# Reworked tail of the FFN down-projection and final RMSNorm: first two output rows interleaved, last row split into sequence halves with per-half norm and store

A Trainium2 kernel in Tile, reviewed for correctness before it was run.

## The reference

~~~python
import jax, jax.numpy as jnp
from jax import lax
import numpy as np
D_MODEL = 1024
BATCH = 1
SEQ = 256
DEPTH = 2
POOL_GROUPS = 4
POOL_GROUP_DIM = 128
POOL_WIDTH = POOL_GROUPS * POOL_GROUP_DIM
POOL_WINDOWS = (2, 4, 8, 16)
LRU_HEADS = 10
LRU_HEAD_DIM = 128
LRU_WIDTH = LRU_HEADS * LRU_HEAD_DIM
CONV_WIDTH = 4
LRU_C = 8.0
D_FF = 2816
EPS = 1e-6
IN_WIDTH = POOL_WIDTH + 2 * LRU_WIDTH + 2 * D_MODEL
kernel_name = "macaron_pool_rglru_gated_hybrid"
def rmsnorm(x, g):
    xf = x.astype(jnp.float32)
    var = jnp.mean(xf * xf, axis=-1, keepdims=True)
    return (xf * lax.rsqrt(var + EPS) * g.astype(jnp.float32)).astype(x.dtype)
def swiglu_ffn(h, w_up, w_down):
    u = h @ w_up
    a, b = jnp.split(u, 2, axis=-1)
    return (jax.nn.silu(a) * b) @ w_down
def causal_pool_minus_self(u, window):
    b, s, c = u.shape
    uf = u.astype(jnp.float32)
    cs = jnp.cumsum(uf, axis=1)
    cs_pad = jnp.concatenate([jnp.zeros((b, 1, c), jnp.float32), cs], axis=1)
    prev = jnp.concatenate([jnp.zeros((b, window - 1, c), jnp.float32), cs_pad[:, : s - window + 1]], axis=1)
    count = jnp.minimum(jnp.arange(1, s + 1, dtype=jnp.float32), float(window))[None, :, None]
    return ((cs - prev) / count - uf).astype(u.dtype)
def pool_mixer(u, w_grp, b_grp, scale):
    b, s, _ = u.shape
    ug = u.reshape(b, s, POOL_GROUPS, POOL_GROUP_DIM)
    pooled = jnp.stack([causal_pool_minus_self(ug[:, :, g], POOL_WINDOWS[g]) for g in range(POOL_GROUPS)], axis=2)
    mixed = jnp.einsum('bsgc,gcd->bsgd', pooled, w_grp) + b_grp
    return mixed.reshape(b, s, POOL_WIDTH) * scale
def causal_depthwise_conv(u, w, bias):
    s = u.shape[1]
    up = jnp.pad(u, ((0, 0), (CONV_WIDTH - 1, 0), (0, 0)))
    y = sum(up[:, k:k + s] * w[k] for k in range(CONV_WIDTH))
    return y + bias
def _lru_combine(left, right):
    a_l, b_l = left
    a_r, b_r = right
    return a_l * a_r, a_r * b_l + b_r
def rg_lru(u, w_a, b_a, w_x, b_x, lam):
    b, s, _ = u.shape
    uh = u.reshape(b, s, LRU_HEADS, LRU_HEAD_DIM)
    r = jax.nn.sigmoid(jnp.einsum('bshd,hde->bshe', uh, w_a) + b_a).reshape(b, s, LRU_WIDTH)
    i = jax.nn.sigmoid(jnp.einsum('bshd,hde->bshe', uh, w_x) + b_x).reshape(b, s, LRU_WIDTH)
    log_a = -LRU_C * r.astype(jnp.float32) * jax.nn.softplus(-lam.astype(jnp.float32))
    a = jnp.exp(log_a)
    mult = jnp.sqrt(-jnp.expm1(2.0 * log_a))
    bx = mult * (i * u).astype(jnp.float32)
    _, h = lax.associative_scan(_lru_combine, (a, bx), axis=1)
    return h.astype(u.dtype)
def hybrid_mixer(h, w_in, pool_w, pool_b, pool_scale, w_pool_up, conv_w, conv_b,
                 lru_w_a, lru_b_a, lru_w_x, lru_b_x, lru_lambda, w_lru_up, w_out):
    proj = h @ w_in
    s1 = POOL_WIDTH
    s2 = s1 + LRU_WIDTH
    s3 = s2 + LRU_WIDTH
    u_pool, u_lru, u_gelu, g_logits = proj[..., :s1], proj[..., s1:s2], proj[..., s2:s3], proj[..., s3:]
    y_pool = pool_mixer(u_pool, pool_w, pool_b, pool_scale) @ w_pool_up
    v = causal_depthwise_conv(u_lru, conv_w, conv_b)
    y_lru = (rg_lru(v, lru_w_a, lru_b_a, lru_w_x, lru_b_x, lru_lambda) * jax.nn.gelu(u_gelu)) @ w_lru_up
    g = jax.nn.sigmoid(g_logits)
    g_pool, g_lru = g[..., :D_MODEL], g[..., D_MODEL:]
    return (g_pool * y_pool + g_lru * y_lru) @ w_out
def setup_inputs(seed: int = 0) -> dict:
    key = jax.random.key(seed)
    ks = jax.random.split(key, 26)
    f32 = jnp.float32
    def nrm(k, shape, fan_in):
        return jax.random.normal(k, shape, f32) * (fan_in ** -0.5)
    def gain(k, shape):
        return 1.0 + 0.02 * jax.random.normal(k, shape, f32)
    def small(k, shape):
        return 0.01 * jax.random.normal(k, shape, f32)
    L = DEPTH
    a_c = jax.random.uniform(ks[17], (L, LRU_WIDTH), f32, 0.9, 0.999)
    sig = a_c ** (1.0 / LRU_C)
    lam = jnp.log(sig) - jnp.log1p(-sig)
    return {
        "x": jax.random.normal(ks[0], (BATCH, SEQ, D_MODEL), f32),
        "norm_ffn1": gain(ks[1], (L, D_MODEL)),
        "ffn1_w_up": nrm(ks[2], (L, D_MODEL, 2 * D_FF), D_MODEL),
        "ffn1_w_down": nrm(ks[3], (L, D_FF, D_MODEL), D_FF),
        "norm_mix": gain(ks[4], (L, D_MODEL)),
        "w_in": nrm(ks[5], (L, D_MODEL, IN_WIDTH), D_MODEL),
        "pool_w": nrm(ks[6], (L, POOL_GROUPS, POOL_GROUP_DIM, POOL_GROUP_DIM), POOL_GROUP_DIM),
        "pool_b": small(ks[7], (L, POOL_GROUPS, POOL_GROUP_DIM)),
        "pool_scale": 1.0 + 0.1 * jax.random.normal(ks[8], (L, POOL_WIDTH), f32),
        "w_pool_up": nrm(ks[9], (L, POOL_WIDTH, D_MODEL), POOL_WIDTH),
        "conv_w": nrm(ks[10], (L, CONV_WIDTH, LRU_WIDTH), CONV_WIDTH),
        "conv_b": small(ks[11], (L, LRU_WIDTH)),
        "lru_w_a": nrm(ks[12], (L, LRU_HEADS, LRU_HEAD_DIM, LRU_HEAD_DIM), LRU_HEAD_DIM),
        "lru_b_a": small(ks[13], (L, LRU_HEADS, LRU_HEAD_DIM)),
        "lru_w_x": nrm(ks[14], (L, LRU_HEADS, LRU_HEAD_DIM, LRU_HEAD_DIM), LRU_HEAD_DIM),
        "lru_b_x": small(ks[15], (L, LRU_HEADS, LRU_HEAD_DIM)),
        "lru_lambda": lam,
        "w_lru_up": nrm(ks[16], (L, LRU_WIDTH, D_MODEL), LRU_WIDTH),
        "w_out": nrm(ks[18], (L, D_MODEL, D_MODEL), D_MODEL),
        "norm_ffn2": gain(ks[19], (L, D_MODEL)),
        "ffn2_w_up": nrm(ks[20], (L, D_MODEL, 2 * D_FF), D_MODEL),
        "ffn2_w_down": nrm(ks[21], (L, D_FF, D_MODEL), D_FF),
        "final_norm": gain(ks[22], (D_MODEL,)),
    }
def reference(x, norm_ffn1, ffn1_w_up, ffn1_w_down, norm_mix, w_in, pool_w, pool_b, pool_scale,
              w_pool_up, conv_w, conv_b, lru_w_a, lru_b_a, lru_w_x, lru_b_x, lru_lambda, w_lru_up,
              w_out, norm_ffn2, ffn2_w_up, ffn2_w_down, final_norm):
    for l in range(DEPTH):
        x = x + 0.5 * swiglu_ffn(rmsnorm(x, norm_ffn1[l]), ffn1_w_up[l], ffn1_w_down[l])
        x = x + hybrid_mixer(rmsnorm(x, norm_mix[l]), w_in[l], pool_w[l], pool_b[l], pool_scale[l],
                             w_pool_up[l], conv_w[l], conv_b[l], lru_w_a[l], lru_b_a[l],
                             lru_w_x[l], lru_b_x[l], lru_lambda[l], w_lru_up[l], w_out[l])
        x = x + 0.5 * swiglu_ffn(rmsnorm(x, norm_ffn2[l]), ffn2_w_up[l], ffn2_w_down[l])
    return rmsnorm(x, final_norm)
_drawn_inputs = setup_inputs
def setup_inputs(seed=0):
    import zlib
    import numpy as np
    out = dict(_drawn_inputs(seed))
    spreads = {}
    factors = {'norm_ffn1': 4.611,
     'norm_mix': 3.973,
     'pool_b': 38.33,
     'conv_b': 3.323,
     'lru_b_a': 42.157,
     'lru_b_x': 29.992,
     'norm_ffn2': 5.807,
     'final_norm': 7.96}
    for name, (base, spread) in spreads.items():
        noise = np.random.default_rng([zlib.crc32(name.encode()), seed]).standard_normal(out[name].shape)
        drawn = base * np.exp(spread * noise) if base else spread * noise
        out[name] = __import__('jax').numpy.asarray(drawn.astype(out[name].dtype))
    for name, factor in factors.items():
        out[name] = (out[name] * factor).astype(out[name].dtype)
    return out
~~~

## The kernel before

This version passed the check below.

~~~python
import heapq
from contextlib import ExitStack
import concourse.bass as bass
import concourse.tile as tile
from concourse import mybir
from concourse._compat import with_exitstack
F32 = mybir.dt.float32
F32R = mybir.dt.float32r
AF = mybir.ActivationFunctionType
ALU = mybir.AluOpType
D = 1024
S = 256
DEPTH = 2
KD = D // 128
FF = 2816
KF = FF // 128
PG = 4
WINDOWS = (2, 4, 8, 16)
PADP = 16
UW = PADP + S
NH = 10
CW = 4
EPS = 1e-6
LRU_C = 8.0
P_N1, P_NM, P_N2, P_PB, P_PS, P_CW, P_CB, P_BA, P_BX, P_LAM = 0, 8, 16, 24, 28, 32, 72, 82, 92, 102
P_LAYER = 112
P_FIN = DEPTH * P_LAYER
P_INV = P_FIN + KD
P_COLS = P_INV + 16
CHUNK = 8
HEAD = [[2, 2, 4], [4, 4], [4, 4], [4, 4]]
NRAW = 5
NSPL = 7
LINE = 16
SPARE = 64
WARM = 7
C_POOL, C_LRU, C_GELU, C_GP, C_GL = 0, 4, 14, 24, 32
LAT = 0.14
HOP = {("DVE", "DVE"): 0.12, ("ACT", "ACT"): 0.06, ("PE", "PE"): 0.0, ("DMA", "ACT"): 2.2, ("DMA", "DVE"): 2.2,
       ("ACT", "DMA"): 1.6, ("DVE", "DMA"): 1.6, ("PE", "DVE"): 0.2, ("PE", "ACT"): 0.2}
IN_ORDER = ("PE", "DMA")
LOAD = 1.3
class Op:
    __slots__ = ("eng", "dur", "fn", "deps", "succ", "seq", "left", "ready", "start", "end", "tail", "table")
    def __init__(self, eng, dur, fn, seq, table):
        self.eng, self.dur, self.fn, self.seq, self.table = eng, dur, fn, seq, table
        self.deps, self.succ = {}, []
class Buf:
    def __init__(self, plan, alloc, prev=None):
        self.t = None
        self.ops = []
        self.last, self.readers = {}, {}
        def fn():
            self.t = alloc()
        self.alloc = plan.add(None, 0.0, fn, after=prev.ops if prev else ())
class Plan:
    def __init__(self):
        self.ops = []
        self.prev = {}
    def add(self, eng, dur, fn, r=(), w=(), after=(), table=None):
        op = Op(eng, dur, fn, len(self.ops), table)
        def dep(o, kind):
            if o is op:
                return
            hop = HOP.get((o.eng, eng), LAT)
            if o.eng is None:
                hop = 0.0
            elif kind == "order" and o.eng == eng:
                hop = 0.0
            op.deps[o] = max(hop, op.deps.get(o, 0.0))
        for o in after:
            dep(o, "order")
        for b, i in r:
            dep(b.alloc, "order")
            if i in b.last:
                dep(b.last[i], "data")
        for b, i in w:
            dep(b.alloc, "order")
            if i in b.last:
                dep(b.last[i], "order")
            for o in b.readers.get(i, ()):
                dep(o, "order")
        for b, i in r:
            b.readers.setdefault(i, []).append(op)
            b.ops.append(op)
        for b, i in w:
            b.last[i] = op
            b.readers[i] = []
            b.ops.append(op)
        if eng in IN_ORDER:
            if eng in self.prev:
                op.deps.setdefault(self.prev[eng], 0.0)
            self.prev[eng] = op
        self.ops.append(op)
        return op
    def schedule(self):
        ops = self.ops
        for o in ops:
            o.left = len(o.deps)
            o.ready = 0.0
            for d, hop in o.deps.items():
                d.succ.append((o, hop))
        for o in reversed(ops):
            o.tail = o.dur + max((hop + s.tail for s, hop in o.succ), default=0.0)
        whole = max(o.tail for o in ops)
        free = {}
        table = None
        wait = {}
        def release(o):
            for s, hop in o.succ:
                s.left -= 1
                s.ready = max(s.ready, o.end + hop)
                if s.left == 0:
                    arrive(s)
        def arrive(o):
            if o.eng is None:
                o.start = o.end = o.ready
                release(o)
            else:
                wait.setdefault(o.eng, []).append(o)
        for o in ops:
            if not o.deps and o.left == 0:
                arrive(o)
        late = 0.0
        while any(wait.values()):
            e, eng = min((max(free.get(g, 0.0), min(o.ready for o in w)), g) for g, w in wait.items() if w)
            w = wait[eng]
            now = [o for o in w if o.ready <= e + 1e-9]
            def cost(o):
                return LOAD if eng == "ACT" and o.table is not None and o.table != table else 0.0
            best = max(now, key=lambda o: (o.tail, -o.seq))
            end = e + cost(best) + best.dur
            soon = [o for o in w if e < o.ready < end and o.tail > best.tail]
            if soon:
                u = max(soon, key=lambda o: (o.tail, -o.seq))
                slack_u = whole + late - u.tail - u.ready
                slack_b = whole + late - best.tail - e
                if slack_u < end - u.ready and slack_b > u.ready - e + u.dur:
                    best, e = u, u.ready
            w.remove(best)
            best.start = e
            best.end = e + cost(best) + best.dur
            if eng == "ACT" and best.table is not None:
                table = best.table
            free[eng] = best.end
            if eng == "PE":
                late = max(late, best.end + best.tail - best.dur - whole)
            release(best)
        return sorted(ops, key=lambda o: (o.start, o.seq))
def t_act(n, ptrs=0):
    return 0.094 + 0.000833 * n + 0.092 * ptrs
def t_dve(n, ptrs=0):
    return 0.068 + 0.001042 * n + 0.06 * ptrs
T_MM = 0.327
T_MM_WIDE = 0.3245
KH = KF // 2
LAYER = 2 * 3 * KF * KD + 40 * KD + PG + 2 * NH + KD * PG + KD * NH + KD * KD
NARROW = 3 * KF * KD, LAYER - 3 * KF * KD - KD * KD
class Trunk:
    def __init__(self):
        self.plan = Plan()
        self.order = []
        self.runs = []
        self.env = None
        self.group, self.sizes, self.later = [], [], []
        self.build()
    def act(self, out, in_, func, r, w, n, scale=1.0, bias=None, after=()):
        ptrs = (not isinstance(scale, float)) + (bias is not None)
        table = None if func in (AF.Copy, AF.Identity, AF.Square) else func
        if func == AF.Tanh:
            table = None
        def fn():
            kw = {}
            if bias is not None:
                kw["bias"] = bias()
            self.env.nc.scalar.activation(
                out=out(), in_=in_(), func=func, scale=scale if isinstance(scale, float) else scale(), **kw)
        return self.plan.add("ACT", t_act(n, ptrs), fn, r, w, after, table)
    def dve(self, dur, fn, r, w, after=()):
        return self.plan.add("DVE", dur, lambda: fn(self.env.nc.vector), r, w, after)
    def tt(self, out, a, b, op, r, w, n):
        return self.dve(t_dve(n), lambda v: v.tensor_tensor(out=out(), in0=a(), in1=b(), op=op), r, w)
    def stt(self, out, a, s, b, op0, op1, r, w, n):
        return self.dve(
            t_dve(n, not isinstance(s, float)),
            lambda v: v.scalar_tensor_tensor(
                out=out(), in0=a(), scalar=s if isinstance(s, float) else s(), in1=b(), op0=op0, op1=op1), r, w)
    def split(self, hi, lo, src, r, wh, wl, n):
        self.act(hi, src, AF.Copy, r, wh, n)
        self.tt(lo, src, lambda: hi().bitcast(F32), ALU.subtract, tuple(r) + tuple(wh), wl, n)
    def one(self, name, shape, dtype=F32):
        return Buf(self.plan, lambda: self.env.one.tile(shape, dtype, name=name))
    def big(self, tag, name, shape, dtype):
        prev = self.bigs.get(tag)
        b = Buf(self.plan, lambda: self.env.big.tile(shape, dtype, tag=tag, name=name), prev)
        self.bigs[tag] = b
        return b
    def psum(self):
        n = len(self.ps)
        b = Buf(self.plan, lambda: self.env.psp.tile([128, 2, S], F32, tag="ps", name="ps"),
                self.ps[n - 8] if n >= 8 else None)
        self.ps.append(b)
        return b
    def dma_in(self, fn, dur, w):
        self.plan.add("DMA", dur, fn, (), w)
    def chunk(self, q):
        prev = self.raws[q - NRAW] if q >= NRAW else None
        raw = Buf(self.plan, lambda: self.env.rawp.tile([128, CHUNK * 128], F32, tag="raw", name="raw"), prev)
        prev_h, prev_l = self.spl[q - NSPL] if q >= NSPL else (None, None)
        hi = Buf(self.plan, lambda: self.env.splp.tile([128, CHUNK * 128 + SPARE], F32R, tag="wh", name="wh"), prev_h)
        lo = Buf(self.plan, lambda: self.env.splp.tile([128, CHUNK * 128 + SPARE], F32R, tag="wl", name="wl"), prev_l)
        self.raws.append(raw)
        self.spl.append((hi, lo))
        return raw, hi, lo
    def chunk_run(self, q, o, n, d):
        raw = self.raws[q]
        hi, lo = self.spl[q]
        def load():
            self.env.nc.sync.dma_start(
                out=raw.t[:, o * 128:(o + n) * 128],
                in_=self.env.wts[d * 16384:(d + n) * 16384].rearrange("(p f) -> p f", p=128))
        self.dma_in(load, 0.182 * n, [(raw, o)])
        kind = self.kind(q)
        for a, b in ((o, o + 1), (o + 1, o + n)) if kind in ("low", "high") else ((o, o + n),):
            h = LINE if kind == "narrow" or (kind == "low" and a == 0) else SPARE
            e = 0 if kind == "high" and a == 0 else LINE
            at = lambda t, c, a=a, b=b: (lambda: t.t[:, c + a * 128:c + b * 128])
            self.split(at(hi, h), at(lo, e), at(raw, 0), [(raw, o)], [(hi, a)], [(lo, a)], (b - a) * 128)
            for i in range(a, b):
                self.where.append((q, (hi, a), h + i * 128, (lo, a), e + i * 128))
    def kind(self, q):
        d = q * CHUNK % LAYER
        if q < len(HEAD):
            return "head"
        if NARROW[0] <= d < NARROW[1]:
            return "narrow"
        return ("low", "high")[(d - (0 if d < NARROW[0] else NARROW[1])) // CHUNK % 2]
    def more_weights(self):
        q = len(self.raws)
        d = len(self.where)
        self.chunk(q)
        o = 0
        left = self.total - d
        for n in (HEAD[q] if q < len(HEAD) else [min(CHUNK, left)]):
            self.chunk_run(q, o, n, d + o)
            self.runs.append(n)
            o += n
    def next_tile(self, tag):
        c = len(self.order)
        self.order.append(tag)
        while c >= len(self.where):
            self.more_weights()
        q, hk, h, lk, e = self.where[c]
        hi, lo = self.spl[q]
        return lambda: hi.t[:, h:h + 128], lambda: lo.t[:, e:e + 128], [hk, lk]
    def mm(self, tag, ps, half, xh, xl, r, start, stop):
        assert not self.group
        wh, wl, keys = self.next_tile(tag)
        def fn():
            t = self.env.nc.tensor
            out = ps.t[:, half, :]
            t.matmul(out, lhsT=wh(), rhs=xh(), start=start, stop=False)
            t.matmul(out, lhsT=wh(), rhs=xl(), start=False, stop=False)
            t.matmul(out, lhsT=wl(), rhs=xh(), start=False, stop=stop)
        self.plan.add("PE", T_MM, fn, keys + list(r), [(ps, half)])
    def mm_wide(self, tag, ps, x, r, start, stop):
        kind = self.kind(self.where[len(self.order)][0] if len(self.order) < len(self.where) else len(self.raws))
        self.group.append((self.next_tile(tag), ps, x, r, start, stop, kind))
        if len(self.group) == (self.sizes[0] if self.sizes else CHUNK):
            self.flush()
    def flush(self):
        if self.group:
            self.sizes = self.sizes[1:]
            for second in (False, True):
                kind = self.group[0][-1]
                low = (kind == "high" or (kind == "head" and len(self.sizes) % 2 == 0)) == second
                for (wh, wl, (hk, lk)), ps, x, r, start, stop, _ in self.group:
                    def fn(wh=wh, wl=wl, ps=ps, x=x, first=start and not second, last=stop and second, low=low):
                        t = self.env.nc.tensor
                        if low:
                            t.matmul(ps.t[:, 0, :], lhsT=wl(), rhs=x()[:, 0, :], start=first, stop=last,
                                     skip_group_check=True)
                        else:
                            t.matmul(ps.t, lhsT=wh(), rhs=x(), start=first, stop=last, skip_group_check=True)
                    if low:
                        self.plan.add("PE", T_MM_WIDE / 3, fn, [lk, r[0]], [(ps, 0), (ps, 1)] if second else [(ps, 0)])
                    else:
                        self.plan.add("PE", T_MM_WIDE * 2 / 3, fn, [hk] + list(r), [(ps, 0), (ps, 1)])
            self.group = []
        later, self.later = self.later, []
        for fn in later:
            fn()
    def then(self, fn):
        self.later.append(fn)
        if not self.group:
            self.flush()
    def prep_x(self, m, gain, key):
        X, XS = self.X, self.XS
        x = lambda: self.x(m)
        hi = self.act(lambda: XS.t[:, m, 0, :], x, AF.Copy, [(X, m), key], [(XS, (m, 0))], S, scale=gain)
        self.stt(lambda: XS.t[:, m, 1, :], x, gain, lambda: XS.t[:, m, 0, :].bitcast(F32), ALU.mult, ALU.subtract,
                 [(X, m), (XS, (m, 0)), key], [(XS, (m, 1))], S)
        return hi
    def prep_sq(self, m, add=True, after=()):
        X, A, Q = self.X, self.acc, self.sq
        x = lambda: self.x(m)
        if m == 0:
            self.act(lambda: A.t, x, AF.Square, [(X, m)], [(A, 0)], S, after=after)
        else:
            i = m % 2
            self.act(lambda: Q.t[:, i, :], x, AF.Square, [(X, m)], [(Q, i)], S, after=after)
            if add:
                self.tt(lambda: A.t, lambda: A.t, lambda: Q.t[:, i, :], ALU.add, [(A, 0), (Q, i)], [(A, 0)], S)
    def norm_r(self, after=None, last=False):
        ps = self.psum()
        A, R, SD, Q = self.acc, self.rt, self.sd, self.sq
        self.plan.add(
            "PE", 0.43,
            lambda: self.env.nc.tensor.matmul(ps.t[:, 0, :], lhsT=self.ones.t, rhs=A.t, start=True, stop=not last),
            [(A, 0), (self.ones, 0)], [(ps, 0)])
        if last:
            i = (KD - 1) % 2
            self.plan.add(
                "PE", 0.43,
                lambda: self.env.nc.tensor.matmul(ps.t[:, 0, :], lhsT=self.ones.t, rhs=Q.t[:, i, :], start=False, stop=True),
                [(Q, i), (self.ones, 0)], [(ps, 0)])
        o = self.act(lambda: SD.t, lambda: ps.t[:, 0, :], AF.Sqrt, [(ps, 0), (self.eps, 0)], [(SD, 0)], S,
                     scale=1.0 / D, bias=lambda: self.eps.t)
        self.dve(1.67, lambda v: v.reciprocal(out=R.t, in_=SD.t), [(SD, 0)], [(R, 0)])
        if after is not None:
            self.preload(after, [o])
    def preload(self, func, after):
        self.act(lambda: self.dummy.t, lambda: self.eps.t, func, [(self.eps, 0)], [(self.dummy, 0)], 1, after=after)
    def x(self, m):
        return self.X.t[:, KD + m * S:KD + (m + 1) * S]
    def par(self, c, n=1):
        return lambda: self.prm.t[:, c:c + n]
    def scaled(self, ps, dst, w):
        self.tt(dst, lambda: ps.t, lambda: self.rt.t[:, None, :].to_broadcast([128, 2, S]), ALU.mult,
                [(ps, 0), (ps, 1), (self.rt, 0)], w, 2 * S)
    def xmm(self, tag, ps, half, k):
        self.mm(tag, ps, half, lambda: self.XS.t[:, k, 0, :], lambda: self.XS.t[:, k, 1, :],
                [(self.XS, (k, 0)), (self.XS, (k, 1))], k == 0, k == KD - 1)
    def new_x(self, m, ps, scale, gain, wide):
        X = self.X
        if wide:
            L = self.sd
            low = lambda: L.t
            self.act(low, lambda: ps.t[:, 1, :], AF.Copy, [(ps, 1)], [(L, 0)], S, scale=scale)
        self.stt(lambda: self.x(m), lambda: ps.t[:, 0, :], scale, lambda: self.x(m), ALU.mult, ALU.add,
                 [(ps, 0), (X, m)], [(X, m)], S)
        if wide:
            self.tt(lambda: self.x(m), lambda: self.x(m), low, ALU.add, [(X, m), (L, 0)], [(X, m)], S)
        if gain is not None:
            self.prep_x(m, self.par(gain + m), (self.prm, 0))
        self.prep_sq(m, gain is not None or m < KD - 1)
        if gain is None:
            if m == 0:
                self.XF = self.big("U", "XF", [128, KD, S], F32)
            XF = self.XF
            self.act(lambda: XF.t[:, m, :], lambda: self.x(m), AF.Copy, [(X, m), (self.prm, 0)], [(XF, m)], S,
                     scale=self.par(P_FIN + m))
    def ffn(self, l, wu, wd, gain, first):
        halves = (self.big("A", "GA", [128, KH, 2, S], F32R), self.big("B", "GB", [128, KH, 2, S], F32R))
        FT = self.big("V", "FT", [128, NH, S], F32)
        final = gain is None
        last = []
        def g(j):
            b = halves[j // KH]
            return b, (lambda: b.t[:, j % KH, :, :]), (b, (j, 0)), (b, (j, 1))
        def evac(j, ps):
            a, c = 2 * (j % 3), 6 + j % 3
            for h in range(2):
                t = lambda h=h: FT.t[:, a + h, :]
                self.act(t, lambda h=h: ps[h].t[:, 1, :], AF.Copy, [(ps[h], 1)], [(FT, a + h)], S)
                self.tt(t, lambda h=h: ps[h].t[:, 0, :], t, ALU.add, [(ps[h], 0), (FT, a + h)], [(FT, a + h)], S)
            both = lambda: FT.t[:, a:a + 2, :]
            tk = [(FT, a), (FT, a + 1)]
            self.tt(both, both, lambda: self.rt.t[:, None, :].to_broadcast([128, 2, S]), ALU.mult, tk + [(self.rt, 0)], tk,
                    2 * S)
            s = lambda: FT.t[:, c, :]
            last.append(self.act(s, lambda: FT.t[:, a, :], AF.Silu, [(FT, a)], [(FT, c)], S))
            self.tt(s, s, lambda: FT.t[:, a + 1, :], ALU.mult, [(FT, a + 1), (FT, c)], [(FT, c)], S)
            _, v, hi, lo = g(j)
            self.split(lambda: v()[:, 0, :], lambda: v()[:, 1, :], s, [(FT, c)], [hi], [lo], S)
        def up(ps, h, j, k):
            self.mm_wide((wu, l, k, h * KF + j), ps, lambda: self.XS.t[:, k, :, :],
                         [(self.XS, (k, 0)), (self.XS, (k, 1))], k == 0, k == KD - 1)
        ps = {}
        if first:
            self.sizes = [n for runs in HEAD for n in runs]
        pairs = [(j, h) for h in range(2) for j in range(2)]
        for p in pairs:
            ps[p] = self.psum()
        for p in (pairs,) if first else (pairs[:2], pairs[2:]):
            for k in range(KD):
                for j, h in p:
                    up(ps[j, h], h, j, k)
            if p == pairs[:2]:
                self.then(lambda: self.norm_r(AF.Silu))
        for j in range(KF):
            if j >= 2:
                for h in range(2):
                    ps[j, h] = self.psum()
                    for k in range(KD):
                        up(ps[j, h], h, j, k)
                    if first and (j, h) == (2, 0):
                        self.then(lambda: self.norm_r(AF.Silu))
            if not first or j >= 2:
                for i in range(0 if first and j == 2 else j, j + 1):
                    self.then(lambda i=i: evac(i, (ps[i, 0], ps[i, 1])))
        assert not self.group
        self.preload(AF.Sqrt, last)
        for m in range(KD):
            pm = self.psum()
            wide = not (final and m == KD - 1)
            for k in range(KF):
                _, v, hi, lo = g(k)
                tag = (wd, l, k, m)
                if wide:
                    self.mm_wide(tag, pm, v, [hi, lo], k == 0, k == KF - 1)
                else:
                    self.mm(tag, pm, 0, lambda v=v: v()[:, 0, :], lambda v=v: v()[:, 1, :], [hi, lo], k == 0, k == KF - 1)
            if final and m == KD - 2:
                self.flush()
            self.then(lambda m=m, pm=pm, wide=wide: self.new_x(m, pm, 0.5, gain, wide))
    def mixer(self, l, gain):
        c0 = l * P_LAYER
        prm = (self.prm, 0)
        def col(base, i):
            return self.par(c0 + base + i)
        VHL = self.big("A", "VHL", [128, 2 * NH, S], F32R)
        MB = self.big("B", "MB", [128, KF * S], F32)
        g_at = 0
        u_at = KD * S
        s_at = u_at + PG * UW
        V = self.big("V", "V", [128, NH, S], F32)
        TT = self.big("T", "TT", [128, NH, S], F32)
        PHL = self.big("P", "PHL", [128, 2 * PG, S], F32R)
        I = self.big("I", "I", [128, NH, S], F32)
        U = self.big("U", "U", [128, NH, CW - 1 + S], F32)
        def G(m, n=1):
            return lambda: MB.t[:, g_at + m * S:g_at + (m + n) * S].rearrange("p (m t) -> p m t", t=S)
        def MG(m, n=1):
            return lambda: MB.t[:, s_at + m * S:s_at + (m + n) * S].rearrange("p (m t) -> p m t", t=S)
        def UP(g, lo, hi, n=1):
            return lambda: MB.t[:, u_at + g * UW:u_at + (g + n) * UW].rearrange("p (g t) -> p g t", t=UW)[:, :, lo:hi]
        def SS(i, g, lo, hi, n=1):
            o = s_at + i * PG * UW
            return lambda: MB.t[:, o + g * UW:o + (g + n) * UW].rearrange("p (g t) -> p g t", t=UW)[:, :, lo:hi]
        self.dve(0.1, lambda v: v.memset(U.t[:, :, 0:CW - 1], 0.0), (), [(U, h) for h in range(NH)])
        self.dve(0.1, lambda v: v.memset(UP(0, 0, PADP, PG)(), 0.0), (), [(MB, ("u", g)) for g in range(PG)])
        def win_pair(c):
            ps = self.psum()
            for h in range(2):
                for k in range(KD):
                    self.xmm(("w_in", l, k, c + h), ps, h, k)
            return ps
        ps = [self.psum(), self.psum()]
        for h in range(2):
            for k in range(KD):
                for i in range(2):
                    self.xmm(("w_in", l, k, C_POOL + 2 * i + h), ps[i], h, k)
                if h == 0 and k == 5:
                    self.norm_r(AF.Sigmoid)
        for i in range(2):
            self.scaled(ps[i], UP(2 * i, PADP, UW, 2), [(MB, ("u", 2 * i)), (MB, ("u", 2 * i + 1))])
        for g in range(PG):
            sh = 1 << g
            lo = 2 * sh - 1
            w = WINDOWS[g]
            i = g % 2
            a, b = (UP(g, lo, UW, PG - g), UP(g, lo - sh, UW - sh, PG - g)) if g == 0 else (
                SS(1 - i, g, lo, UW, PG - g), SS(1 - i, g, lo - sh, UW - sh, PG - g))
            src = [(MB, ("u" if g == 0 else ("s", 1 - i), e)) for e in range(g, PG)]
            self.tt(SS(i, g, lo, UW, PG - g), a, b, ALU.add, src, [(MB, (("s", i), e)) for e in range(g, PG)],
                    (PG - g) * UW)
            own, u = (MB, (("s", i), g)), (MB, ("u", g))
            row = lambda lo, hi, i=i, g=g: (lambda: SS(i, g, lo, hi)()[:, 0, :])
            uro = lambda lo, hi, g=g: (lambda: UP(g, lo, hi)()[:, 0, :])
            self.tt(row(0, w - 1), row(PADP, PADP + w - 1), self.par(P_INV, w - 1), ALU.mult, [own, prm], [own], w)
            self.stt(row(PADP, UW), row(PADP, UW), 1.0 / w, uro(PADP, UW), ALU.mult, ALU.subtract, [own, u], [own], S)
            self.tt(row(PADP, PADP + w - 1), row(0, w - 1), uro(PADP, PADP + w - 1), ALU.subtract, [own, u], [own], w)
            self.split(lambda g=g: PHL.t[:, g, :], lambda g=g: PHL.t[:, PG + g, :], row(PADP, UW), [own], [(PHL, g)],
                       [(PHL, PG + g)], S)
        def pool_mix():
            for i in range(PG // 2):
                ps = self.psum()
                for a in range(2):
                    g = 2 * i + a
                    self.mm(("pool_w", l, 0, g), ps, a, lambda g=g: PHL.t[:, g, :], lambda g=g: PHL.t[:, PG + g, :],
                            [(PHL, g), (PHL, PG + g)], True, True)
                for a in range(2):
                    g = 2 * i + a
                    self.dve(0.45, lambda v, a=a, g=g, ps=ps: v.tensor_scalar(
                        out=TT.t[:, g, :], in0=ps.t[:, a, :], scalar1=col(P_PB, g)(), scalar2=col(P_PS, g)(),
                        op0=ALU.add, op1=ALU.mult), [(ps, a), prm], [(TT, g)])
                g = 2 * i
                self.split(lambda g=g: PHL.t[:, g:g + 2, :], lambda g=g: PHL.t[:, PG + g:PG + g + 2, :],
                           lambda g=g: TT.t[:, g:g + 2, :], [(TT, g), (TT, g + 1)], [(PHL, g), (PHL, g + 1)],
                           [(PHL, PG + g), (PHL, PG + g + 1)], 2 * S)
        def pool_up(ms):
            for i in ms:
                ps = self.psum()
                for a in range(2):
                    for k in range(PG):
                        self.mm(("w_pool_up", l, k, 2 * i + a), ps, a, lambda k=k: PHL.t[:, k, :],
                                lambda k=k: PHL.t[:, PG + k, :], [(PHL, k), (PHL, PG + k)], k == 0, k == PG - 1)
                self.tt(MG(2 * i, 2), lambda ps=ps: ps.t, G(2 * i, 2), ALU.mult,
                        [(ps, 0), (ps, 1), (MB, ("g", i))], [(MB, ("m", 2 * i)), (MB, ("m", 2 * i + 1))] + sums, 2 * S)
        sums = [(MB, (("s", i), g)) for i in range(2) for g in range(PG)]
        sig = []
        def lru_in(i):
            ps = win_pair(C_LRU + 2 * i)
            hs = (2 * i, 2 * i + 1)
            self.scaled(ps, lambda: U.t[:, 2 * i:2 * i + 2, CW - 1:], [(U, h) for h in hs])
            for w in range(CW - 1, -1, -1):
                for h in hs:
                    v = lambda h=h: V.t[:, h, :]
                    u = lambda h=h, w=w: U.t[:, h, w:w + S]
                    if w == CW - 1:
                        self.act(v, u, AF.Identity, [(U, h), prm], [(V, h)], S, scale=col(P_CW, w * NH + h),
                                 bias=col(P_CB, h))
                    else:
                        self.stt(v, u, col(P_CW, w * NH + h), v, ALU.mult, ALU.add, [(U, h), (V, h), prm], [(V, h)], S)
            s = slice(2 * i, 2 * i + 2)
            self.split(lambda: VHL.t[:, s, :], lambda: VHL.t[:, NH + 2 * i:NH + 2 * i + 2, :], lambda: V.t[:, s, :],
                       [(V, h) for h in hs], [(VHL, h) for h in hs], [(VHL, NH + h) for h in hs], 2 * S)
        def gate(c, i, after=()):
            ps = win_pair(c + 2 * i)
            d = G(2 * i, 2)
            self.scaled(ps, d, [(MB, ("g", i))])
            return self.act(d, d, AF.Sigmoid, [(MB, ("g", i))], [(MB, ("g", i))], 2 * S, after=after)
        for kind, i in self.head:
            if kind == "L":
                lru_in(i)
            elif kind == "M":
                pool_mix()
            else:
                sig.append(gate(C_GP, i))
        R = self.big("U", "R", [128, NH, S], F32)
        def lru_gates(hs):
            for h in hs:
                ps = self.psum()
                for a in range(2):
                    self.mm((("lru_w_a", "lru_w_x")[a], l, 0, h), ps, a, lambda h=h: VHL.t[:, h, :],
                            lambda h=h: VHL.t[:, NH + h, :], [(VHL, h), (VHL, NH + h)], True, True)
                for a, (dst, b) in enumerate(((R, P_BA), (I, P_BX))):
                    sig.append(self.act(lambda h=h, dst=dst: dst.t[:, h, :], lambda a=a, ps=ps: ps.t[:, a, :], AF.Sigmoid,
                                        [(ps, a), prm], [(dst, h)], S, bias=col(b, h)))
        def pair(b, h):
            return lambda: b.t[:, h:h + 2, :]
        lru_gates(range(0, NH // 2))
        pool_up((0, 1))
        lru_gates(range(NH // 2, NH))
        pool_up((2, 3))
        for h in range(0, NH, 2):
            hh = (h, h + 1)
            self.tt(pair(I, h), pair(I, h), pair(V, h), ALU.mult, [(I, e) for e in hh] + [(V, e) for e in hh],
                    [(I, e) for e in hh], 2 * S)
        exps = []
        sp = (self.sp, 0)
        for h in range(0, NH, 2):
            hh = (h, h + 1)
            for e in hh:
                c = l * NH + e
                r = lambda e=e: R.t[:, e, :]
                self.act(lambda e=e: TT.t[:, e, :], r, AF.Tanh, [(R, e), sp], [(TT, e)], S,
                         scale=lambda c=c: self.sp.t[:, 0, c:c + 1])
                exps.append(self.act(r, r, AF.Exp, [(R, e), sp], [(R, e)], S, scale=lambda c=c: self.sp.t[:, 1, c:c + 1],
                                     after=sig))
            ts, rs = [(TT, e) for e in hh], [(R, e) for e in hh]
            self.stt(pair(TT, h), pair(R, h), 1.0, pair(TT, h), ALU.add, ALU.mult, ts + rs, ts, 2 * S)
            self.dve(0.07 + 0.00052 * 2 * S, lambda v, h=h: v.tensor_scalar(
                out=pair(R, h)(), in0=pair(TT, h)(), scalar1=-1.0, scalar2=1.0, op0=ALU.mult, op1=ALU.add), ts, rs)
            self.stt(pair(TT, h), pair(TT, h), 2.0, pair(TT, h), ALU.subtract, ALU.mult, ts, ts, 2 * S)
        roots = []
        for b in range(2):
            hs = range(b * NH // 2, (b + 1) * NH // 2)
            ts = [(TT, e) for e in hs]
            d = lambda hs=hs: TT.t[:, hs[0]:hs[-1] + 1, :]
            roots.append(self.act(d, d, AF.Sqrt, ts, ts, len(hs) * S, scale=-1.0, after=exps))
        for h in range(0, NH, 2):
            hh = (h, h + 1)
            ii, ts = [(I, e) for e in hh], [(TT, e) for e in hh]
            self.tt(pair(I, h), pair(TT, h), pair(I, h), ALU.mult, ts + ii, ii, 2 * S)
            for e in hh:
                self.dve(0.34, lambda v, e=e: v.tensor_tensor_scan(
                    out=TT.t[:, e, :], data0=R.t[:, e, :], data1=I.t[:, e, :], initial=0.0, op0=ALU.mult, op1=ALU.add),
                    [(R, e), (I, e)], [(TT, e)])
        ZHL = self.big("A", "ZHL", [128, 2 * NH, S], F32R)
        gelus = []
        for i in range(NH // 2):
            ps = win_pair(C_GELU + 2 * i)
            h = 2 * i
            hh = (h, h + 1)
            vv, ts = [(V, e) for e in hh], [(TT, e) for e in hh]
            self.scaled(ps, pair(V, h), vv)
            gelus.append(self.act(pair(V, h), pair(V, h), AF.Gelu_apprx_tanh, vv, vv, 2 * S, after=roots))
            self.tt(pair(TT, h), pair(TT, h), pair(V, h), ALU.mult, ts + vv, ts, 2 * S)
            self.split(pair(ZHL, h), pair(ZHL, NH + h), pair(TT, h), ts, [(ZHL, e) for e in hh],
                       [(ZHL, NH + e) for e in hh], 2 * S)
        sig = [gate(C_GL, i, gelus) for i in range(KD // 2)]
        self.preload(AF.Sqrt, sig)
        def lru_up(ps, m, k):
            self.mm(("w_lru_up", l, k, m), ps, 0, lambda: ZHL.t[:, k, :], lambda: ZHL.t[:, NH + k, :],
                    [(ZHL, k), (ZHL, NH + k)], k == 0, k == NH - 1)
        half = KD // 2
        ps = [self.psum() for m in range(half)]
        for k in range(NH):
            for m in range(half):
                lru_up(ps[m], m, k)
        MS = (self.big("U", "MU", [128, KD // 2, 2, S], F32R), self.big("I", "MI", [128, KD // 2, 2, S], F32R))
        def ms(m):
            b = MS[m // half]
            return (lambda: b.t[:, m % half, :, :]), (b, (m, 0)), (b, (m, 1))
        for m in range(KD):
            if m >= half:
                ps.append(self.psum())
                for k in range(NH):
                    lru_up(ps[m], m, k)
            g, mg = (MB, ("g", m // 2)), (MB, ("m", m))
            gm = (MB, ("t", m))
            gv = lambda m=m: G(m)()[:, 0, :]
            mv = lambda m=m: MG(m)()[:, 0, :]
            self.tt(gv, lambda p=ps[m]: p.t[:, 0, :], gv, ALU.mult, [(ps[m], 0), g], [gm], S)
            self.tt(mv, mv, gv, ALU.add, [mg, gm], [mg], S)
            v, hi, lo = ms(m)
            self.split(lambda v=v: v()[:, 0, :], lambda v=v: v()[:, 1, :], mv, [mg], [hi], [lo], S)
        def out_mm(ps, m, k):
            v, hi, lo = ms(k)
            self.mm_wide(("w_out", l, k, m), ps, v, [hi, lo], k == 0, k == KD - 1)
        ps = [self.psum(), self.psum()]
        for k in range(KD):
            for m in range(2):
                out_mm(ps[m], m, k)
        for m in range(KD):
            if m >= 2:
                ps.append(self.psum())
                for k in range(KD):
                    out_mm(ps[m], m, k)
            self.then(lambda m=m: self.new_x(m, ps[m], 1.0, gain, True))
    def softplus(self):
        n = DEPTH * NH
        W = self.one("sp_w", [128, 5, n])
        self.sp = self.one("sp", [128, 2, n])
        prm, ww, sp = (self.prm, 0), (W, 0), (self.sp, 0)
        def head(v):
            lam, nl, y = (W.t[:, i, :] for i in range(3))
            for l in range(DEPTH):
                v.tensor_copy(out=lam[:, l * NH:(l + 1) * NH], in_=self.par(l * P_LAYER + P_LAM, NH)())
            v.tensor_scalar(out=nl, in0=lam, scalar1=-1.0, scalar2=None, op0=ALU.mult)
            v.tensor_tensor(out=y, in0=lam, in1=nl, op=ALU.min)
        def tail(v):
            _, nl, y, s, q = (W.t[:, i, :] for i in range(5))
            v.tensor_scalar(out=s, in0=y, scalar1=2.0, scalar2=None, op0=ALU.add)
            v.reciprocal(out=s, in_=s)
            v.tensor_tensor(out=s, in0=s, in1=y, op=ALU.mult)
            v.tensor_tensor(out=q, in0=s, in1=s, op=ALU.mult)
            v.tensor_scalar(out=y, in0=q, scalar1=1.0 / 17, scalar2=1.0 / 15, op0=ALU.mult, op1=ALU.add)
            for d in (13, 11, 9, 7, 5, 3, 1):
                v.tensor_tensor(out=y, in0=y, in1=q, op=ALU.mult)
                v.tensor_scalar(out=y, in0=y, scalar1=1.0 / d, scalar2=None, op0=ALU.add)
            v.tensor_tensor(out=y, in0=y, in1=s, op=ALU.mult)
            v.tensor_scalar(out=nl, in0=nl, scalar1=0.0, scalar2=None, op0=ALU.max)
            v.scalar_tensor_tensor(out=y, in0=y, scalar=2.0, in1=nl, op0=ALU.mult, op1=ALU.add)
            v.tensor_scalar(out=self.sp.t[:, 0, :], in0=y, scalar1=0.5 * LRU_C, scalar2=None, op0=ALU.mult)
            v.tensor_scalar(out=self.sp.t[:, 1, :], in0=y, scalar1=-LRU_C, scalar2=None, op0=ALU.mult)
        y = lambda: W.t[:, 2, :]
        self.dve(1.0, head, [prm], [ww])
        self.act(y, y, AF.Exp, [ww], [ww], n, after=())
        self.dve(5.0, tail, [ww], [ww, sp])
    def build(self):
        self.bigs, self.ps, self.raws, self.spl, self.where = {}, [], [], [], []
        self.head = [("L", 0), ("G", 0), ("L", 1), ("G", 1), ("L", 2), ("G", 2), ("L", 3), ("M", 0), ("L", 4), ("G", 3)]
        self.total = DEPTH * (2 * (2 * KF * KD + KD * KF) + 40 * KD + PG + 2 * NH + KD * PG + KD * NH + KD * KD)
        self.X = self.one("XG", [128, KD + KD * S])
        self.XS = Buf(self.plan, lambda: self.env.xsp.tile([128, KD, 2, S], F32R, name="XS"))
        self.prm = self.one("prm", [128, P_COLS])
        self.ones = self.one("ones", [128, 128])
        self.eps = self.one("eps", [128, 1])
        self.dummy = self.one("dummy", [128, 1])
        self.rt = self.one("rt", [128, S])
        self.sd = self.one("sd", [128, S])
        self.acc = self.one("acc", [128, S])
        self.sq = self.one("sq", [128, 2, S])
        X = self.X
        self.dve(0.15, lambda v: v.memset(self.eps.t, EPS), (), [(self.eps, 0)])
        self.dve(0.15, lambda v: v.memset(self.ones.t, 1.0), (), [(self.ones, 0)])
        self.preload(AF.Silu, ())
        ps = self.psum()
        for _ in range(WARM):
            self.plan.add(
                "PE", 0.427,
                lambda: self.env.nc.tensor.matmul(ps.t[:, 0, 0:128], lhsT=self.ones.t, rhs=self.ones.t, start=True, stop=True),
                [(self.ones, 0)], [(ps, 0)])
        def load_x(lo, hi):
            a = 0 if lo == 0 else KD + lo * S
            self.dma_in(lambda: self.env.nc.sync.dma_start(out=X.t[:, a:KD + hi * S], in_=self.env.xt[:, a:KD + hi * S]),
                        0.37 * (hi - lo), [(X, m) for m in range(lo, hi)] + ([(X, "g")] if lo == 0 else []))
        xs = [(0, 1), None, (1, 2), (2, 3), (3, 4), (4, 6), (6, 8)]
        for q, runs in enumerate(HEAD):
            self.chunk(q)
            o = 0
            for n in runs:
                x = xs.pop(0) if xs else None
                if x is not None:
                    load_x(*x)
                self.chunk_run(q, o, n, len(self.where))
                self.runs.append(n)
                o += n
        while len(self.raws) < NRAW:
            self.more_weights()
        self.dma_in(lambda: self.env.nc.sync.dma_start(out=self.prm.t, in_=self.env.par), 0.4, [(self.prm, 0)])
        his = [self.prep_x(m, lambda m=m: X.t[:, m:m + 1], (X, "g")) for m in range(KD)]
        for m in range(KD):
            self.prep_sq(m, after=[his[min(m + 2, KD - 1)]])
        for l in range(DEPTH):
            c0 = l * P_LAYER
            self.ffn(l, "ffn1_w_up", "ffn1_w_down", c0 + P_NM, l == 0)
            if l == 0:
                self.softplus()
            self.mixer(l, c0 + P_N2)
            self.ffn(l, "ffn2_w_up", "ffn2_w_down", c0 + P_LAYER + P_N1 if l < DEPTH - 1 else None, False)
        assert len(self.order) == self.total
        self.norm_r(last=True)
        XF = self.XF
        for m, n in ((0, 1), (1, 2), (3, 2), (5, 2), (7, 1)):
            xs = [(XF, e) for e in range(m, m + n)]
            v = lambda m=m, n=n: XF.t[:, m:m + n, :]
            self.tt(v, v, lambda n=n: self.rt.t[:, None, :].to_broadcast([128, n, S]), ALU.mult, xs + [(self.rt, 0)], xs,
                    n * S)
            self.plan.add(
                "DMA", 0.37 * n, lambda m=m, n=n, v=v: self.env.nc.sync.dma_start(out=self.env.out[:, m:m + n, :], in_=v()),
                xs, ())
TRUNK = Trunk()
class Env:
    pass
@with_exitstack
def tile_trunk(ctx: ExitStack, tc: tile.TileContext, xt: bass.AP, par: bass.AP, wts: bass.AP, out: bass.AP):
    trunk = Trunk()
    env = Env()
    env.nc, env.xt, env.par, env.wts, env.out = tc.nc, xt, par, wts, out
    env.one = ctx.enter_context(tc.tile_pool(name="one", bufs=1))
    env.rawp = ctx.enter_context(tc.tile_pool(name="rawp", bufs=NRAW))
    env.splp = ctx.enter_context(tc.tile_pool(name="splp", bufs=NSPL))
    env.xsp = ctx.enter_context(tc.tile_pool(name="xsp", bufs=1))
    env.big = ctx.enter_context(tc.tile_pool(name="big", bufs=1))
    env.psp = ctx.enter_context(tc.tile_pool(name="psp", bufs=8, space=bass.MemoryType.PSUM))
    trunk.env = env
    with tc.manual_schedule():
        for op in trunk.plan.schedule():
            op.fn()
def _stream(i, np):
    flat = np.empty(TRUNK.total * 128 * 128, np.float32)
    o = 0
    for n in TRUNK.runs:
        d = flat[o * 128 * 128:(o + n) * 128 * 128].reshape(128, n, 128)
        for t in range(n):
            name, l, k, c = TRUNK.order[o + t]
            w = i[name][l]
            d[:, t] = w[c] if w.ndim == 3 else w[k * 128:(k + 1) * 128, c * 128:(c + 1) * 128]
        o += n
    return flat
def _params(i, np):
    def cols(v):
        return v.reshape(-1, 128).T
    out = []
    for l in range(DEPTH):
        out += [cols(i["norm_ffn1"][l]), cols(i["norm_mix"][l]), cols(i["norm_ffn2"][l]), cols(i["pool_b"][l]),
                cols(i["pool_scale"][l]), cols(i["conv_w"][l]), cols(i["conv_b"][l]), cols(i["lru_b_a"][l]),
                cols(i["lru_b_x"][l]), cols(i["lru_lambda"][l])]
    out.append(cols(i["final_norm"]))
    out.append(np.broadcast_to((1.0 / np.arange(1, 17)).astype(np.float32), (128, 16)))
    return np.concatenate(out, axis=1)
def kernel(**inputs):
    import numpy as np
    import concourse.bacc as _bacc
    from concourse.bass_utils import run_bass_kernel_spmd as _run
    i = {k: np.asarray(v) for k, v in inputs.items()}
    arrays = {
        "in_x": np.concatenate([
            i["norm_ffn1"][0].reshape(KD, 128).T,
            i["x"][0].T.reshape(KD, 128, S).transpose(1, 0, 2).reshape(128, KD * S)], axis=1),
        "in_par": np.ascontiguousarray(_params(i, np)),
        "in_w": _stream(i, np),
    }
    nc = _bacc.Bacc("TRN2", target_bir_lowering=False, num_devices=1)
    args = [nc.dram_tensor(n, a.shape, F32, kind="ExternalInput").ap() for n, a in arrays.items()]
    args.append(nc.dram_tensor("out_0", (128, KD, S), F32, kind="ExternalOutput").ap())
    with tile.TileContext(nc) as tc:
        tile_trunk(tc, *args)
    r = _run(nc, [arrays], core_ids=[0])
    o = r.results[0]["out_0"]
    return np.ascontiguousarray(o.transpose(1, 0, 2).reshape(D, S).T)[None]
~~~

## The change

The change shortens the kernel's end and the seam between the up and down projections. Every down-projection now starts with output rows 0 and 1 interleaved over k, so the PE has more work per gate tile while the last gates are still being evacuated. In the final FFN the last row is computed in two sequence halves, so the first half's residual, norm, scaling and store run while the PE works on the second half. The weight chunks that feed the last row are laid out as "narrow", with one high split and one low split per chunk.

~~~diff
--- before.py
+++ after.py
@@ -231,9 +231,9 @@
     def kind(self, q):
         d = q * CHUNK % LAYER
         if q < len(HEAD):
             return "head"
-        if NARROW[0] <= d < NARROW[1]:
+        if NARROW[0] <= d < NARROW[1] or q * CHUNK >= self.total - KF - CHUNK:
             return "narrow"
         return ("low", "high")[(d - (0 if d < NARROW[0] else NARROW[1])) // CHUNK % 2]
     def more_weights(self):
         q = len(self.raws)
@@ -310,26 +310,18 @@
             i = m % 2
             self.act(lambda: Q.t[:, i, :], x, AF.Square, [(X, m)], [(Q, i)], S, after=after)
             if add:
                 self.tt(lambda: A.t, lambda: A.t, lambda: Q.t[:, i, :], ALU.add, [(A, 0), (Q, i)], [(A, 0)], S)
-    def norm_r(self, after=None, last=False):
+    def norm_r(self, after):
         ps = self.psum()
-        A, R, SD, Q = self.acc, self.rt, self.sd, self.sq
+        A, R, SD = self.acc, self.rt, self.sd
         self.plan.add(
-            "PE", 0.43,
-            lambda: self.env.nc.tensor.matmul(ps.t[:, 0, :], lhsT=self.ones.t, rhs=A.t, start=True, stop=not last),
+            "PE", 0.43, lambda: self.env.nc.tensor.matmul(ps.t[:, 0, :], lhsT=self.ones.t, rhs=A.t, start=True, stop=True),
             [(A, 0), (self.ones, 0)], [(ps, 0)])
-        if last:
-            i = (KD - 1) % 2
-            self.plan.add(
-                "PE", 0.43,
-                lambda: self.env.nc.tensor.matmul(ps.t[:, 0, :], lhsT=self.ones.t, rhs=Q.t[:, i, :], start=False, stop=True),
-                [(Q, i), (self.ones, 0)], [(ps, 0)])
         o = self.act(lambda: SD.t, lambda: ps.t[:, 0, :], AF.Sqrt, [(ps, 0), (self.eps, 0)], [(SD, 0)], S,
                      scale=1.0 / D, bias=lambda: self.eps.t)
         self.dve(1.67, lambda v: v.reciprocal(out=R.t, in_=SD.t), [(SD, 0)], [(R, 0)])
-        if after is not None:
-            self.preload(after, [o])
+        self.preload(after, [o])
     def preload(self, func, after):
         self.act(lambda: self.dummy.t, lambda: self.eps.t, func, [(self.eps, 0)], [(self.dummy, 0)], 1, after=after)
     def x(self, m):
         return self.X.t[:, KD + m * S:KD + (m + 1) * S]
@@ -410,21 +402,84 @@
                 for i in range(0 if first and j == 2 else j, j + 1):
                     self.then(lambda i=i: evac(i, (ps[i, 0], ps[i, 1])))
         assert not self.group
         self.preload(AF.Sqrt, last)
-        for m in range(KD):
+        pms = [self.psum(), self.psum()]
+        for k in range(KF):
+            for m in range(2):
+                _, v, hi, lo = g(k)
+                self.mm_wide((wd, l, k, m), pms[m], v, [hi, lo], k == 0, k == KF - 1)
+        for m in range(2):
+            self.then(lambda m=m: self.new_x(m, pms[m], 0.5, gain, True))
+        for m in range(2, KD):
             pm = self.psum()
-            wide = not (final and m == KD - 1)
+            if final and m == KD - 1:
+                self.flush()
+                self.last_row(pm, [(self.next_tile((wd, l, k, m)),) + g(k)[1:] for k in range(KF)])
+                continue
             for k in range(KF):
                 _, v, hi, lo = g(k)
-                tag = (wd, l, k, m)
-                if wide:
-                    self.mm_wide(tag, pm, v, [hi, lo], k == 0, k == KF - 1)
-                else:
-                    self.mm(tag, pm, 0, lambda v=v: v()[:, 0, :], lambda v=v: v()[:, 1, :], [hi, lo], k == 0, k == KF - 1)
-            if final and m == KD - 2:
-                self.flush()
-            self.then(lambda m=m, pm=pm, wide=wide: self.new_x(m, pm, 0.5, gain, wide))
+                self.mm_wide((wd, l, k, m), pm, v, [hi, lo], k == 0, k == KF - 1)
+            self.then(lambda m=m, pm=pm: self.new_x(m, pm, 0.5, gain, True))
+    def last_row(self, pl, tiles):
+        m = KD - 1
+        X, XF, A, Q, R, SD = self.X, self.XF, self.acc, self.sq, self.rt, self.sd
+        H = S // 2
+        n = len(tiles)
+        half = [slice(t * H, (t + 1) * H) for t in range(2)]
+        ph = [self.psum() for t in range(2)]
+        pn = [self.psum() for t in range(2)]
+        def products(t, a, b):
+            for k in range(a, b):
+                (wh, wl, (hk, lk)), v, hi, lo = tiles[k]
+                self.plan.add("PE", T_MM / 3, lambda k=k, wh=wh, v=v: self.env.nc.tensor.matmul(
+                    ph[t].t[:, :, 0:H], lhsT=wh(), rhs=v()[:, :, half[t]], start=k == 0, stop=k == n - 1), [hk, hi, lo],
+                    [(ph[t], 0)])
+        def add(t, ps, v):
+            xs = lambda: self.x(m)[:, half[t]]
+            self.stt(xs, lambda: v(ps.t), 0.5, xs, ALU.mult, ALU.add, [(ps, 0), (X, m), (X, (m, t))], [(X, (m, t))], H)
+        def high(t):
+            for h in range(2):
+                add(t, ph[t], lambda p, h=h: p[:, h, 0:H])
+        def low(t):
+            add(t, pl, lambda p: p[:, 0, half[t]])
+        def row(t):
+            xs = lambda: self.x(m)[:, half[t]]
+            xk = (X, (m, t))
+            self.act(lambda: Q.t[:, t, 0:H], xs, AF.Square, [xk], [(Q, t)], H)
+            self.act(lambda: XF.t[:, m, half[t]], xs, AF.Copy, [xk, (self.prm, 0)], [(XF, (m, t))], H,
+                     scale=self.par(P_FIN + m))
+        def end(t):
+            s = half[t]
+            for i, (r, key) in enumerate(((lambda: A.t[:, s], (A, 0)), (lambda: Q.t[:, t, 0:H], (Q, t)))):
+                self.plan.add("PE", 0.25, lambda i=i, r=r: self.env.nc.tensor.matmul(
+                    pn[t].t[:, 0, 0:H], lhsT=self.ones.t, rhs=r(), start=i == 0, stop=i == 1), [key, (self.ones, 0)],
+                    [(pn[t], 0)])
+            self.act(lambda: SD.t[:, s], lambda: pn[t].t[:, 0, 0:H], AF.Sqrt, [(pn[t], 0), (self.eps, 0)], [(SD, t)], H,
+                     scale=1.0 / D, bias=lambda: self.eps.t)
+            self.dve(0.9, lambda v: v.reciprocal(out=R.t[:, s], in_=SD.t[:, s]), [(SD, t)], [(R, t)])
+            for a, b in ((0, 4), (4, 8)):
+                v = lambda a=a, b=b: XF.t[:, a:b, s]
+                keys = [(XF, e) for e in range(a, min(b, m))] + ([(XF, (m, t))] if b > m else [])
+                outk = [(XF, (e, t)) for e in range(a, b)]
+                self.tt(v, v, lambda a=a, b=b: R.t[:, None, s].to_broadcast([128, b - a, H]), ALU.mult, keys + [(R, t)], outk,
+                        (b - a) * H)
+                self.plan.add("DMA", 0.2 * (b - a), lambda a=a, b=b, v=v: self.env.nc.sync.dma_start(
+                    out=self.env.out[:, a:b, s], in_=v()), outk, ())
+        products(0, 0, n)
+        high(0)
+        for k, ((wh, wl, (hk, lk)), v, hi, lo) in enumerate(tiles):
+            self.plan.add("PE", T_MM / 3, lambda k=k, wl=wl, v=v: self.env.nc.tensor.matmul(
+                pl.t[:, 0, :], lhsT=wl(), rhs=v()[:, 0, :], start=k == 0, stop=k == n - 1), [lk, hi], [(pl, 0)])
+        low(0)
+        row(0)
+        low(1)
+        products(1, 0, 2 * n // 3)
+        end(0)
+        products(1, 2 * n // 3, n)
+        high(1)
+        row(1)
+        end(1)
     def mixer(self, l, gain):
         c0 = l * P_LAYER
         prm = (self.prm, 0)
         def col(base, i):
@@ -722,18 +777,8 @@
                 self.softplus()
             self.mixer(l, c0 + P_N2)
             self.ffn(l, "ffn2_w_up", "ffn2_w_down", c0 + P_LAYER + P_N1 if l < DEPTH - 1 else None, False)
         assert len(self.order) == self.total
-        self.norm_r(last=True)
-        XF = self.XF
-        for m, n in ((0, 1), (1, 2), (3, 2), (5, 2), (7, 1)):
-            xs = [(XF, e) for e in range(m, m + n)]
-            v = lambda m=m, n=n: XF.t[:, m:m + n, :]
-            self.tt(v, v, lambda n=n: self.rt.t[:, None, :].to_broadcast([128, n, S]), ALU.mult, xs + [(self.rt, 0)], xs,
-                    n * S)
-            self.plan.add(
-                "DMA", 0.37 * n, lambda m=m, n=n, v=v: self.env.nc.sync.dma_start(out=self.env.out[:, m:m + n, :], in_=v()),
-                xs, ())
 TRUNK = Trunk()
 class Env:
     pass
 @with_exitstack
~~~

## The check

The check is the build for the chip, then a run in the instruction-level simulator with its race detector on. The run must end, and the outputs must be finite and agree with the reference within bounds. The ways it can end:

A. it passes
B. a data race: two accesses to the same memory (SBUF, PSUM or DRAM) that nothing orders, a PSUM bank conflict among them
C. a semaphore race: a wait that different increments can meet, or an increment or clear that is not ordered with a wait and can change what the wait sees
D. deadlock or hang: instructions wait on each other for ever, whether the build finds the cycle, the simulator stops, or the run times out
E. NaN or inf turns up in an output or on the way
F. wrong values: finite, but they differ from the reference by more than the check allows
G. a read of memory that was never written or still holds another tile's data, or an access out of bounds
H. the build refuses the kernel: no space, an operand or instruction that the hardware rules do not allow, or a check of the builder such as low-precision accumulation
I. the chip stops the program with an error

## The review, before the run

Tile derives semaphores from emission order, and emission follows the plan. The main risk is therefore a dependency the plan's keys miss, or an `after=prev.ops` list captured too early.

**PSUM slots.** Number the final down-projection tiles `pms` = i and i+1, rows 2–6 = i+2..i+6, `pl` = i+7, `ph` = i+8 and i+9, `pn` = i+10 and i+11.
- `ph` and `pn` follow the ops of i..i+3. Those are rows 0–3, whose `new_x` ops must already be in the plan.
- `self.flush()` runs before `self.last_row(...)`, so every deferred `then` has been added, row 6 included.
- `pl` follows i-1, whose evacuation was added before `assert not self.group`.
- At most eight tiles are live. `ph[0]` is written before `pl`, although `pl` is allocated first. Slots are given at first write, and the old `norm_r` between `pairs[:2]` and `pairs[2:]` already did the same.

**Weight chunks.** The total is 2·1576 = 3152 tiles, and the last row is tiles 3130–3151.
- The threshold is 3152−22−8 = 3122, so chunks 391–393 (tiles 3128–3151) are narrow.
- Tiles 3128 and 3129 are row 6's wide leftovers. They flush as a group of two, low first. This is the existing "low" path.
- Chunks 392 and 393 are created inside the list comprehension before any last-row matmul is planned. Their predecessors are split buffers 385 and 386 and raw buffers 387 and 388, all fully consumed.
- The narrow width 16+1024 fits in 1088.

**Interleaved rows 0 and 1.** Tags are `(wd, l, k, m)` in consumption order, and `_stream` follows `order`. The start flag falls on k=0 in the first pass for each bank. The 44 tiles leave four in a group, so both `new_x` calls defer to the next flush. Non-final layers total 176 tiles, or 22 full groups.

**Mixed keys in `last_row`.** This area deserves the least trust.
- X: `add` reads `(X, m)` and chains through `(X, (m, t))`. Old readers of `(X, 7)` feed XS and `acc`, on which the whole up-projection depends.
- SD: `(SD, 1)` is not tied to `new_x`'s use of `(L, 0)`. However, `end(1)` follows `end(0)` on the in-order PE. That matmul reads `(A, 0)` after row 6's square, which follows row 6's last read of `sd`.
- R: `(R, 1)` is not tied to `evac`'s readers of `(rt, 0)`, but all gates precede the down products.
- Q: rows 5 and 6 used `(Q, 1)` and `(Q, 0)`, and `row(t)` waits for those readers. Only `0:H` is written and read.
- XF: `end` reads `(XF, e)` for e below 7 plus `(XF, (7, t))`, writes `(e, t)`, and the DMA reads those keys. The two halves touch disjoint columns.

**Accumulation groups.** `ph[0]`, `ph[1]`, `pl`, `pn[0]` and `pn[1]` are separate full banks. Opening `pn[0]` while `ph[1]` is still accumulating is safe, since a start clears only its own bank (the Trainium skill, "PSUM — Partial Sum Buffer"). Each group has one start and one stop on a constant region.

**PE order.** `end(0)` waits on `row(0)`, which needs `ph[0]` and `pl`, both earlier on the PE. There is no cycle.

**Arithmetic.** wh·ghi + wh·glo + wl·ghi each enter once at scale 0.5. `acc` holds rows 0–6 and Q adds row 7 per half.

**Shapes.** `ph[t].t[:, :, 0:H]` and `v()[:, :, half[t]]` are both [128, 2, 128]. Each `scalar_tensor_tensor` has one PSUM input. Outputs cover 2 halves × 2 row groups, which is all of `out`.

**Closures.** `k`, `wh`, `wl`, `v`, `r`, `a` and `b` are bound as defaults. `t` is a function parameter.

**Residual doubt.** The strided PSUM output and `R.t[:, None, s]` are new forms the builder might refuse.

A 0.89, B 0.02, C 0.01, D 0.02, E 0.01, F 0.02, G 0.01, H 0.02, I 0.00

Forecast: A.

## The result

The version passed the check. It also gave the right result on a Trainium2 chip.

## Which parts matter

Each of these was run through the same check:

- the change without its part at lines 314 to 326 (from `def norm_r(self, after=None, last=False):`) of the kernel before: passed the check
- the change without its part at lines 414 to 426 (from `for m in range(KD):`) of the kernel before: produced NaN or inf ("output 0 (1, 256, 1024): relative error nan (under 2e-2 is asked for); farthest at (0, 0, 0): nan for -6.878539085388184; 262144 of 262144 elements are not finite")

## Why

The version passed and was also right on a Trainium2 chip. Of the two runs with a part left out, one bears on correctness.

**The stores.** The change deletes the store loop at the end of `build`. From then on `out=self.env.out[:, a:b, s], in_=v())` inside `end(t)` is the only write of the output. It runs for both `t` and for `((0, 4), (4, 8))`, which covers all eight row blocks and all 256 columns. It is reached because the last `ffn` call passes `None` as its gain, so `if final and m == KD - 1:` is taken at m = 7.

With the old `for m in range(KD):` put back, nothing calls `last_row`. That run gave NaN in 262144 of 262144 elements, and 256·1024 is 262144. This fits an output that nothing stores. The run therefore shows that deleting the store loop needs the new row loop; the reverse was not run. It does not test the interleaving, the keys or the order inside `last_row`.

**`norm_r`.** With the old signature and matmuls of `norm_r` kept, the check still passed. The remaining calls are `self.norm_r(AF.Silu)` and `self.norm_r(AF.Sigmoid)`, and the old defaults gave them the same matmul, so that part is cleanup.

The rest is read from the code; none of the slips named below was run.

**Row 6 before the last row.** Chunk 391 holds tiles 3128 to 3135. Tiles 3128 and 3129 are the end of row 6 and form an unfinished group of two. `self.flush()` ahead of `self.last_row(` plans their matmuls and then row 6's `new_x`. Without it, row 6 would never reach `acc` or `XF`, yet `end` reads both.

**PSUM tiles.** `ph`, `pl` and `pn` are separate [128, 2, 256] fp32 tiles, each one 2 KiB bank. With n = 22, `products(1, 0, 2 * n // 3)` issues 14 products into `ph[1]`. `end(0)` then starts a group in `pn[0]`, and the other 8 products follow. As "PSUM — Partial Sum Buffer" in the Trainium skill states, a start clears the written bits of its whole bank. If `pn[0]` lay in other columns of `ph[1]`'s bank, the 15th product would overwrite the first 14.

**Slot reuse.** `ph` and `pn` follow the ops of the tiles eight back, which are rows 0 to 3. Those rows' `new_x` ops are already planned, so `after=prev.ops` sees the readers.

**Order on the PE.** In code order come `products(0, 0, n)`, the `pl` loop, `row(0)` and `end(0)`. The norm matmul waits for `row(0)`, which of the last row's matmuls needs only those of `ph[0]` and `pl`, both earlier on the PE, so there is no cycle. Keys resolve to the latest writer planned. If `end(0)` stood above `row(0)`, the read of `(Q, 0)` would tie to row 6's square, and the read of `(XF, (m, 0))` would find no writer, so row 7 of `XF` would be read before it is written.

**New keys over old bytes.** `(SD, 1)` and `(R, 1)` have no direct plan edge to earlier users of the same columns, and `(X, (m, t))` has one to the last writer of `(X, 7)` but none to its readers.
- Old readers of `(X, 7)` feed `XS` and `acc`, which the up-projection and its scaling need.
- `end(1)` reads `(A, 0)`, which comes after row 6's last read of `sd`.
- `evac` reads `rt` before it produces the gates that every down product uses.

These edges are indirect. A half-row op that did not depend on them could be emitted too early.

**Sums.** `ph` gives wh·hi and wh·lo, `pl` gives wl·hi, and each is added once with 0.5. `acc` holds rows 0 to 6, and the second `ones` matmul adds row 7.

**Not settled.** No run isolates the interleaving of rows 0 and 1 or the "narrow" layout of the last three chunks. `where` records each tile's offsets whichever kind a chunk has, so that layout looks like a matter of speed. No timing is shown.

## On a chip

Simulator agreement alone would leave open how the chip's own written bits and bank collisions behave where `pn[0]` opens while `ph[1]` is accumulating; "PSUM — Partial Sum Buffer" in the Trainium skill says wrongly cleared bits raise no error and give only wrong numbers. The result shown includes a right run on a Trainium2 chip, which answers this for that run; whether the tail got faster is not shown.

## The review in hindsight

The forecast was right. The steps that carried it were the count placing tiles 3128 and 3129 in a last group of two ("`self.flush()` runs before `self.last_row(...)`, so every deferred `then` has been added, row 6 included"), and the tracing of `(SD, 1)`, `(R, 1)` and `(X, (m, t))` to indirect edges instead of taking the keys on trust. The latter are places where the plan has no direct edge to the earlier readers.

Two checks were thin. The review says the outputs cover "all of `out`", but not that the old store loop in `build` is gone, so that everything hangs on the branch `if final and m == KD - 1:` being reached. The left-out run that gave NaN in every element shows that coupling. It also never listed the callers of `norm_r` after its defaults were removed; all of them pass `after`, so nothing came of it.

The residual doubt about the strided PSUM output and `R.t[:, None, s]` did not materialise: the build accepted both.

## What to carry to other kernels

When a change moves the final stores into a new function, confirm that the path reaching it is always taken and that its loops cover the whole output; here the new loop's absence, with the old one deleted, left every output element NaN. When a part is left out and the run fails, ask what else that part carried before reading the failure as proof of its finer points. When a new accumulation group opens with a start while another is still running, check that the two are in different banks or quadrants, since a start clears the written bits of its whole bank in the quadrants it writes.
